# A change to a kernel

A Trainium2 kernel in raw Bass. Each change is traced through the code before it is run; then its result is given, and at the end why.

## The inputs

From the reference program:

~~~python
D_MODEL = 1024
BATCH = 1
SEQ = 256
DEPTH = 1
SB_HEADS = 8
SB_HEAD_DIM = 64
MLA_HEADS = 8
QK_NOPE_DIM = 64
QK_ROPE_DIM = 32
V_HEAD_DIM = 64
Q_LORA_RANK = 256
KV_LORA_RANK = 128
SB_WIDTH = SB_HEADS * SB_HEAD_DIM
MLA_WIDTH = MLA_HEADS * V_HEAD_DIM
D_MIX = SB_WIDTH + MLA_WIDTH
IN_COLS = 3 * SB_WIDTH + Q_LORA_RANK + KV_LORA_RANK + QK_ROPE_DIM
D_FF = 2816
CONV_WIDTH = 3
PLE_DIM = 256
Q_BLOCK = 128
ROPE_THETA = 10000.0
NORM_EPS = 1e-6
MAX_POS_OFFSET = 4096
CHUNK = 64
D_MIX_2 = D_MODEL
C_CONV = D_MIX_2 // 4
CONV_WIDTH_2 = 31
N_HEADS = 8
HEAD_DIM = 64
D_ATT = N_HEADS * HEAD_DIM
D_Q_LAT = 256
D_KV_LAT = 128
IDX_HEADS = 8
IDX_DIM = 64
TOPK_MAX = 256
C_POOL = D_MIX_2 // 4
POOL_WINDOWS = (2, 4, 8, 16)
POOL_GROUP = C_POOL // 4
N_GROUPS = 4
EXPERTS_PER_GROUP = 8
N_EXPERTS = N_GROUPS * EXPERTS_PER_GROUP
D_EXPERT = 512
MOE_BLOCK = 128
EPS = 1e-6
IN_SPLITS = (C_CONV, C_CONV, D_Q_LAT, D_KV_LAT, IDX_HEADS * IDX_DIM, IDX_DIM, IDX_HEADS, C_POOL)
def setup_inputs(seed=0):
    out = dict(first_inputs(seed))
    for name, value in second_inputs(seed + 1).items():
        if name != "x":
            out[name + "_2"] = value
    return out
def setup_inputs(seed=0):
    import zlib
    import numpy as np
    out = dict(_drawn_inputs(seed))
    spreads = {}
    factors = {'conv_b': 6.183,
     'g_ple_gate': 5.526,
     'b_ple_gate': 8.0,
     'norm1_g_2': 8.0,
     'conv_b_2': 52.749,
     'conv_ln_g_2': 8.0,
     'conv_ln_b_2': 50.986,
     'q_norm_g_2': 8.0,
     'kv_norm_g_2': 8.0,
     'w_uq_2': 3.159,
     'w_uk_2': 3.061,
     'pool_scale_2': 5.623,
     'norm2_g_2': 5.33,
     'router_g_b_2': 8.0,
     'router_e_b_2': 8.0}
    for name, (base, spread) in spreads.items():
        noise = np.random.default_rng([zlib.crc32(name.encode()), seed]).standard_normal(out[name].shape)
        drawn = base * np.exp(spread * noise) if base else spread * noise
        out[name] = __import__('jax').numpy.asarray(drawn.astype(out[name].dtype))
    for name, factor in factors.items():
        out[name] = (out[name] * factor).astype(out[name].dtype)
    return out
~~~

## The kernel

This version passes the check below. Parts that the changes do not touch are left out, as marked.

~~~python
import math
import concourse.bass as bass
from concourse import mybir
from contextlib import ExitStack
import numpy as np
F32 = mybir.dt.float32
I32 = mybir.dt.int32
ALU = mybir.AluOpType
ACT = mybir.ActivationFunctionType
AX = mybir.AxisListType
S = 256
NE = 32
RING = 6
SLOT = 4096
EPS = 1e-6
# ... lines 16 to 36 left out
class Queue:
    def __init__(self, sem, serial=False):
        self.sem, self.count, self.items, self.serial = sem, 0, [], serial
    def __call__(self, fn, *waits, inc=1):
        if self.serial and self.count:
            waits += ((self.sem, self.count),)
        self.items.append((waits, fn, self.sem if inc else None, 1))
        self.count += 1 if inc else 0
        return (self.sem, self.count)
    def dma(self, fn, sem, value, *waits):
        self.items.append((waits, fn, sem, 16))
        return (sem, value)
    def emit(self, eng):
        seen = {}
        def wait(w):
# ... lines 52 to 58 left out
            if v > seen.get(id(sem), 0):
                eng.wait_ge(sem, v)
                seen[id(sem)] = v
        for waits, fn, sem, by in self.items:
            for w in waits:
# ... lines 64 to 67 left out
            if sem is not None:
                ins.then_inc(sem, by)
def build(nc, A, out, dbg=None):
    with ExitStack() as ctx:
# ... lines 72 to 76 left out
        xT = sb("xT", [128, 2048])
        hT = sb("hT", [128, 2048])
        sq = sb("sq", [128, 2048])
        yT = sb("yT", [128, 2048])
        ar = sb("ar", [128, 17408])
# ... lines 82 to 84 left out
        rb = sb("rb", [128, 2, S])
        sd = sb("sd", [128, 2, S])
        misc = sb("misc", [128, 384])
        ps = ctx.enter_context(nc.psum_tensor("ps", [128, 8, 512], F32))
# ... lines 89 to 93 left out
        def load(name, dst, src):
            return sp.dma(lambda e: e.dma_start(dst, src), sem(f"s_{name}"), 16)
        def col(name, k=0, n=1):
            o = COL[name][0] + k
            return cols[:, o:o + n]
# ... lines 99 to 101 left out
        def tile(buf, k, o=0):
            return buf[:, o + k * S:o + (k + 1) * S]
        def bank(b, lo=0, hi=512):
            return ps[:, b, lo:hi]
# ... lines 106 to 108 left out
        class Slot:
            def __init__(self, src, n):
                i = turn[0] % RING
                turn[0] += 1
                self.i = i
                uses[i] += 1
                dst = ring[:, i * SLOT:i * SLOT + n]
                self.ready = sp.dma(lambda e: e.dma_start(dst, src), s_ring[i], 16 * uses[i], freed[i])
            def ap(self, lo, n):
                return ring[:, self.i * SLOT + lo:self.i * SLOT + lo + n]
            def free(self, token):
                freed[self.i] = token
        def stream(name, j, n=SLOT):
            return Slot(A[name][j][:, 0:n], n)
        read = [None] * 8
        nextb = [0]
        def take():
            b = nextb[0] % 8
            nextb[0] += 1
            return b
        def mm(o, l, r, start, stop, *waits, inc=0):
            return pe(lambda e: e.matmul(o, l, r, start=start, stop=stop, skip_group_check=True), *waits, inc=inc)
        def chain(o, pairs, *waits, first=True):
            n = len(pairs)
            for k, p in enumerate(pairs):
                t = mm(o, p[0], p[1], first and k == 0, k == n - 1, list(waits) if k == 0 else None,
                       p[2] if len(p) > 2 else None, inc=int(k == n - 1))
            return t
        def a_copy(o, i, *w, scale=1.0):
            return act(lambda e: e.activation(o, i, ACT.Copy, scale=scale), *w)
        def a_fn(o, i, f, *w, **kw):
            return act(lambda e: e.activation(o, i, f, **kw), *w)
        def v_copy(o, i, *w):
            return dve(lambda e: e.tensor_copy(o, i), *w)
        def v_tt(o, a, b, op, *w):
            return dve(lambda e: e.tensor_tensor(o, a, b, op), *w)
        def v_ts(o, a, s1, s2, op0, op1, *w):
            if op1 is None:
                return dve(lambda e: e.tensor_scalar(o, a, s1, None, op0), *w)
            return dve(lambda e: e.tensor_scalar(o, a, s1, s2, op0, op1), *w)
        def v_stt(o, a, s, b, op0, op1, *w):
            return dve(lambda e: e.scalar_tensor_tensor(out=o, in0=a, scalar=s, in1=b, op0=op0, op1=op1), *w)
        def p_tt(o, a, b, op, *w):
            return pool(lambda e: e.tensor_tensor(o, a, b, op), *w)
        def dump(name, ap, *waits):
            if dbg is not None:
                tk = sp.dma(lambda e: e.dma_start(dbg[name], ap), sem("sd_" + name), 16, *waits)
                for q in (pe, act, dve, pool):
                    q.items.append(((tk,), None, None, 0))
        d_x = load("x", xT[:, :], A["xT"])
        d_cols = load("cols", cols[:, :], A["cols"])
        d_con = load("con", con[:, :], A["con"])
        pos_i = sq[:, 1024:1024 + S].bitcast(I32)
        d_pos = load("pos", pos_i, A["pos"])
        ident, ntri, ones = cn("ident"), cn("ntri"), cn("ones")
        eps = misc[:, 0:1]
        t_eps = dve(lambda e: e.memset(misc[:, 0:1], EPS))
        t_half = dve(lambda e: e.memset(misc[:, 1:2], 0.0))
        def norm_scale(src, nt, dim, which, *waits):
            t = a_fn(sq[:, 0:nt * S], src, ACT.Square, *waits)
            b = take()
            t = chain(bank(b, 0, S), [(ones, tile(sq, k)) for k in range(nt)], t, read[b], d_con)
            r = rb[:, which, :]
            t = a_fn(sd[:, which, :], bank(b, 0, S), ACT.Sqrt, t, t_eps, bias=eps, scale=1.0 / dim)
            read[b] = t
            return r, dve(lambda e: e.reciprocal(r, sd[:, which, :]), t)
        def apply_norm(dst, src, gain, nt, r, t_r, *waits, at=0):
            out_t = []
# ... lines 177 to 191 stand in the diff
        qn, kvn, cosT, sinT, rt = 13824, 14336, 14592, 14848, 15104
        oT = hT
        t_qz = pool(lambda e: e.memset(ar[:, qz:qz + 2048], 0.0))
        R = slice(64, 96)
        pf, kk, an = ar[R, rt:rt + S], ar[R, rt + S:rt + 2 * S], ar[R, rt + 2 * S:rt + 3 * S]
        t = v_copy(pf, pos_i[R, :], d_pos)
        t = v_ts(pf, pf, con[R, CON["freq"][0]:CON["freq"][0] + 1], None, ALU.mult, None, t, d_con)
        t_ang = t
        C1, C2 = 6.28125, float(np.float32(round((2 * math.pi - 6.28125) * 2 ** 21) / 2 ** 21))
        C3 = 2 * math.pi - C1 - C2
        MAGIC = 12582912.0
        t_tab = []
        for name, add, dst in (("sin", 0.0, sinT), ("cos", 0.25, cosT)):
            t = v_ts(kk, pf, 1.0 / (2 * math.pi), add, ALU.mult, ALU.add, t, t_ang)
# ... lines 206 to 216 left out
        r, t_r = norm_scale(xT[:, :], 8, 1024, 0, d_x)
        th = apply_norm(hT, xT, lambda k: col("g_pre_mix", k), 8, r, t_r)
        def tiles_of(w, m, nt=8, ncol=512, width=128, src=None, toks=None, at=0):
            src, toks = (hT, th) if src is None else (src, toks)
            return [(w.ap(k * ncol + m, width), tile(src, k, at), toks[k]) for k in range(nt)]
        w = stream("win", 0)
        t_q = []
        for j in range(2):
# ... lines 225 to 227 left out
            for lo, hi, par in ((0, 64, 0), (64, 128, 1)):
                dst = ar[lo:hi, qz:qz + 2048].rearrange("p (m e t) -> p m e t", e=2, t=S)[:, 2 * j:2 * j + 2, par, :]
                src = ps[lo:hi, b, :].rearrange("p (m t) -> p m t", t=S)
# ... lines 231 to 254 left out
        chain(bank(bq, 0, S), tiles_of(w, 0, ncol=448), w.ready, read[bq])
        t1 = chain(bank(bq, S, 512), tiles_of(w, 128, ncol=448))
        chain(bank(bk, 0, S), tiles_of(w, 256, ncol=448), read[bk])
# ... lines 258 to 262 left out
        read[bq] = t1 = v_copy(lat[:, 0:512], bank(bq), t1)
        read[bk] = tk = v_copy(lat[:, 512:768], bank(bk, 0, S), t2)
# ... lines 265 to 268 left out
        read[bkr] = tb
# ... lines 270 to 275 left out
        def strict(ap, *w):
            v = ap.rearrange("p (h n) -> p h n", n=384)
            ts = []
# ... lines 279 to 284 left out
        def weighted(i, src, v, t_src, t_vv, obank):
            for par in range(2):
                h = 2 * i + par
                o = ps[64 * par:64 * par + 64, obank, (i % 2) * S:(i % 2) * S + S]
                mm(o, ar[:, v + 64 * h:v + 64 * h + 64], src[:, par * 384:par * 384 + 256], True, False,
                   t_src, t_vv, read[obank] if i % 2 == 0 else None)
                t = mm(o[:, 128:256], ar[:, v + 512 + 64 * h:v + 512 + 64 * h + 64], src[:, par * 384 + 256:par * 384 + 384],
                       False, True, inc=1)
            return t
        def two(b):
            return ps[:, b:b + 2, 0:384]
        def as2(ap):
            return ap.rearrange("p (h n) -> p h n", n=384)
# ... lines 298 to 304 stand in the diff
                mm(ps[:, b + par, 0:256], ar[:, k0:k0 + 128], ar[:, qz + S * h:qz + S * h + S], True, True,
                   read[b], read[b + 1], t_q, t_k)
                t = mm(ps[:, b + par, 256:384], ar[:, k0 + 128:k0 + 256], ar[:, qz + S * h + 128:qz + S * h + S],
                       False, True, inc=1)
            a, l = pair(sA, i), pair(sB, i)
            t_a = a_fn(as2(a), two(b), ACT.Abs, t, z_done.get(i - 2))
            t_a = a_fn(a, a, ACT.Exp, t_a, scale=-1.0)
            t_a = a_fn(l, a, ACT.Ln, t_a, c_done.get(i - 2), bias=1.0)
            z_done[i] = t_a
# ... lines 314 to 320 stand in the diff
                x = l[:, par * 384:par * 384 + 384]
                mm(o[:, 0:256], ntri, x[:, 0:256], False, False, t_sp)
                mm(o[:, 256:384], ntri, x[:, 256:384], False, False)
                t = mm(o[:, 128:256], nones, x[:, 256:384], False, True, inc=1)
            c_done[i] = t
            wt = pair(wT, i)
# ... lines 327 to 340 stand in the diff
        t_osb = []
        for j in range(2):
            read[OB[j]] = a_copy(oT[:, 512 * j:512 * j + 512], bank(OB[j]), pv_done[2 * j + 1])
            t_osb.append(read[OB[j]])
        dump("o_sb", oT[:, 0:1024], t_osb)
        nextb[0] = 0
        r, t_r = norm_scale(lat[:, 0:512], 2, 256, 0, t1, t_osb)
        t_qn = apply_norm(ar, lat, lambda k: col("g_q_lat", k), 2, r, t_r, at=qn)
        r, t_r = norm_scale(lat[:, 512:768], 1, 128, 1, tk)
        t_kvn = v_stt(ar[:, kvn:kvn + S], lat[:, 512:768], col("g_kv_lat"), r, ALU.mult, ALU.mult, t_r)
        w = stream("wqkv", 0, 3072)
# ... lines 352 to 387 left out
        def softmax_heads(score_pair, mask_pair, scale, v, t_vv, bufs, small):
            sbuf, pbuf = bufs
            turned, done = {}, {}
            ptok = {}
            def part1(i):
# ... lines 393 to 398 left out
                t1 = dve(lambda e: e.tensor_reduce(m[:, 0:2], s2[:, :, 0:128], AX.X, ALU.max), t, ptok.get(i - 2))
# ... lines 400 to 414 left out
            def part2(i):
                b = 4
                s = pair(sbuf, i)
                for par in range(2):
                    for n, lo in ((0, 0), (1, 128), (2, 256)):
                        x = s[:, par * 384 + lo:par * 384 + lo + 128]
                        o = ps[:, b + par, n * 128:n * 128 + 128]
                        t = pe(lambda e, x=x, o=o: e.transpose(o, x, ident), ptok[i], read[b], read[b + 1],
                               inc=int(par == 1 and n == 2))
# ... lines 424 to 444 left out
        def mla_mask(i, b, s, t, t_free):
            t = a_copy(as2(s), two(b), t, t_free)
            read[b] = read[b + 1] = t
            ts = []
            for par in range(2):
                x = s[:, par * 384:par * 384 + 384].rearrange("p (c t) -> p c t", t=128)[:, 0:3:2, :]
                ts.append(pool(lambda e, x=x: e.affine_select(out=x, in_=x, pattern=[[0, 2], [-1, 128]], base=0,
                               channel_multiplier=1, compare_op=ALU.is_ge, fill=OUTSIDE), t))
            return ts
        small = misc[:, 16:48]
        done = softmax_heads(mla_scores, mla_mask, 96 ** -0.5, vm, t_vm, (sA, wT), small)
        t_om = []
        for j in range(2):
            read[OB[j]] = a_copy(oT[:, 1024 + 512 * j:1024 + 512 * j + 512], bank(OB[j]), done[2 * j + 1])
            t_om.append(read[OB[j]])
        dump("o_mla", oT[:, 1024:2048], t_om)
        nextb[0] = 0
        r, t_r = norm_scale(oT[:, 0:1024], 4, 512, 0, t_osb)
        tg = apply_norm(hT, hT, lambda k: col("g_grp", k), 4, r, t_r)
# ... lines 464 to 471 stand in the diff
                    b = take()
                    chain(bank(b, 0, S), tiles_of(w, 256 * i, src=src, toks=toks), w.ready, read[b])
# ... lines 474 to 510 stand in the diff
        for j in range(11):
            w = stream("wup", j)
            bufs = []
            for half in range(2):
                b = FB[(2 * j + half) % 4]
                chain(bank(b, 0, S), tiles_of(w, 256 * half), w.ready, read[b])
                t = chain(bank(b, S, 512), tiles_of(w, 256 * half + 128))
                o = gv + 1024 * (j % 2) + 512 * half
                yu = []
                for i in range(2):
                    f = 2 * j + i + 22 * half
                    y, u = ar[:, o + S * i:o + S * i + S], ps[:, b, S * i:S * i + S]
                    t1 = a_fn(y, u, ACT.Identity, t, conv_prev[j % 2], d_cols, scale=col("conv_w", 88 + f),
                              bias=col("conv_b", f))
                    yu.append((f, y, u))
                t2 = [t1, t1]
                for d in (1, 2):
                    for i, (f, y, u) in enumerate(yu):
                        t2[i] = v_stt(y[:, d:S], u[:, 0:S - d], col("conv_w", 44 * (2 - d) + f), y[:, d:S],
                                      ALU.mult, ALU.add, t2[i])
                t1 = t2
                read[b] = t1
                bufs.append((ar[:, o:o + 512], t1))
            w.free(t)
            (g, tg_), (v, tv_) = bufs
            t1 = a_fn(g, g, ACT.Gelu_apprx_tanh, tg_)
# ... lines 537 to 546 stand in the diff
            for k in range(nk):
                for m in range(8):
# ... lines 549 to 559 stand in the diff
        w = stream("wple", 0, 2048)
        nextb[0] = 0
        t_e = []
        for i in range(4):
            b = take()
            for n in range(2):
                t = chain(bank(b, n * S, n * S + S), [(w.ap(k * 1024 + 256 * i + 128 * n, 128), tile(ar, k, pT)) for k in range(2)],
                          w.ready, d_p, read[b])
# ... lines 568 to 590 stand in the diff
                o.append(v_ts(tile(hT, k), tile(hT, k), mod[:, 8 * part_shift + k:8 * part_shift + k + 1], None, ALU.add, None, th[k]))
            return o
        up, cacc, ctmp = 0, 576, 1088
        qi, kiz, cqn, ckvn = 1600, 2624, 3136, 3648
        qu, qabs, vd, score, rel = 3904, 4928, 6976, 8000, 8384
        work, madd = 10432, 10816
        pu, p2, p4, p8, p16, pmx = 11200, 11744, 12288, 12832, 13104, 13376
        sA, wT = 13888, 15424
# ... lines 599 to 605 stand in the diff
        chain(bank(bv, S, 512), tiles_of(w, 128))
        chain(bank(bg, 0, S), tiles_of(w, 256), read[bg])
        t = chain(bank(bg, S, 512), tiles_of(w, 384))
        w.free(t)
        read[bg] = tg = a_fn(ar[:, ctmp:ctmp + 512], bank(bg), ACT.Sigmoid, t, t_x)
# ... lines 611 to 616 stand in the diff
            b = take()
            chain(bank(b, 0, S), tiles_of(w, 256 * j), w.ready, read[b])
            t = chain(bank(b, S, 512), tiles_of(w, 256 * j + 128))
            read[b] = a_copy(ar[:, qi + 512 * j:qi + 512 * j + 512], bank(b), t)
            t_qi.append(read[b])
        w.free(t)
        w = stream("win2", 2)
        bq, bk = take(), take()
        chain(bank(bq, 0, S), tiles_of(w, 0), w.ready, read[bq])
        t1 = chain(bank(bq, S, 512), tiles_of(w, 128))
        chain(bank(bk, 0, S), tiles_of(w, 256), read[bk])
        t = chain(bank(bk, S, 512), tiles_of(w, 384))
        w.free(t)
        read[bq] = t1 = a_copy(yT[:, 0:512], bank(bq), t1)
        tk = a_copy(yT[:, 512:768], bank(bk, 0, S), t)
        a_copy(ar[0:64, kiz:kiz + S], ps[0:64, bk, S:512], t, t_z2)
        read[bk] = t_ki = a_copy(ar[64:128, kiz + S:kiz + 512], ps[64:128, bk, S:512], t, t_z2)
        w = stream("win2", 3, 8 * 264)
        b = take()
        chain(bank(b, 0, S), tiles_of(w, 0, ncol=264), w.ready, read[b])
        t = chain(bank(b, S, 512), tiles_of(w, 128, ncol=264))
        puv = ar[:, pu:pu + 544].rearrange("p (c t) -> p c t", t=272)
        read[b] = t_pu = a_copy(puv[:, :, 16:272], bank(b).rearrange("p (c t) -> p c t", t=S), t, t_z3)
        b = take()
        for j in range(2):
            t = chain(ps[:, b, 8 * j:8 * j + 8],
                      [(hT[:, k * S + 128 * j:k * S + 128 * j + 128], w.ap(k * 264 + 256, 8), th[k]) for k in range(8)], read[b])
        w.free(t)
        wi = misc[:, 336:352]
        read[b] = t_wi = a_copy(wi, ps[:, b, 0:16], t)
        def pview(o, c):
            return ar[:, o:o + 272 * c].rearrange("p (c t) -> p c t", t=272)
        t2 = p_tt(pview(p2, 2)[:, :, 16:272], puv[:, :, 16:272], puv[:, :, 15:271], ALU.add, t_pu)
        t4 = p_tt(pview(p4, 2)[:, :, 16:272], pview(p2, 2)[:, :, 16:272], pview(p2, 2)[:, :, 14:270], ALU.add, t2)
        q4 = pview(p4, 2)[:, 1:2, :]
        t8 = p_tt(pview(p8, 1)[:, :, 16:272], q4[:, :, 16:272], q4[:, :, 12:268], ALU.add, t4)
        q8 = pview(p8, 1)
        t16 = p_tt(pview(p16, 1)[:, :, 16:272], q8[:, :, 16:272], q8[:, :, 8:264], ALU.add, t8)
        rc = CON["rcount"][0]
        tpm = []
        for lo, src, c in ((0, p2, 0), (64, p4, 0), (0, p8, 1), (64, p16, 1)):
            o = ar[lo:lo + 64, pmx + S * c:pmx + S * c + S]
            s_ = ar[lo:lo + 64, src + 16:src + 272]
            tpm.append(p_tt(o, s_, con[lo:lo + 64, rc + S * c:rc + S * c + S], ALU.mult, t16, d_con))
        pmv = ar[:, pmx:pmx + 512].rearrange("p (c t) -> p c t", t=S)
        t_pm = p_tt(pmv, pmv, puv[:, :, 16:272], ALU.subtract, tpm)
        r, t_r = norm_scale(yT[:, 0:512], 2, 256, 0, t1)
        t_cq = apply_norm(ar, yT, lambda k: col("q_norm", k), 2, r, t_r, at=cqn)
        r, t_r = norm_scale(yT[:, 512:768], 1, 128, 1, tk)
        t_ckv = v_stt(ar[:, ckvn:ckvn + S], yT[:, 512:768], col("kv_norm"), r, ALU.mult, ALU.mult, t_r)
# ... lines 667 to 693 left out
        t = v_ts(sc, sc, 512 ** -0.5, 0.0, ALU.mult, ALU.add, t_sc)
        far = ar[0:64, score:score + 384].rearrange("p (c t) -> p c t", t=64)[:, 1:6:4, :]
        t = dve(lambda e: e.memset(far, OUTSIDE), t)
        wk = ar[:, work:work + 384]
        t = v_copy(wk, sc, t)
        tw = [t, t]
        m8 = misc[:, 352:368]
        for rnd in range(8):
            for c, (lo, hi) in enumerate(((0, 128), (128, 384))):
                x, m = wk[:, lo:hi], m8[:, 8 * c:8 * c + 8]
                tw[c] = dve(lambda e, x=x, m=m: e.max(m, x), tw[c])
            for c, (lo, hi) in enumerate(((0, 128), (128, 384))):
                x, m = wk[:, lo:hi], m8[:, 8 * c:8 * c + 8]
# ... lines 707 to 734 stand in the diff
        for j in range(2):
            b = take()
            for n in range(2):
                t = chain(bank(b, n * S, n * S + S),
                          [(w.ap(UQ + k * 512 + 256 * j + 128 * n, 128), tile(ar, k, cqn), t_cq[k]) for k in range(2)], w.ready, read[b])
            read[b] = a_copy(ar[:, qu + 512 * j:qu + 512 * j + 512], bank(b), t)
            t_qu.append(read[b])
        for i in range(4):
            b = take()
            for par in range(2):
                h = 2 * i + par
                t = chain(bank(b, par * S, par * S + S), [(w.ap(UK + 128 * h, 128), tile(ar, i, qu), t_qu)], read[b])
            read[b] = a_copy(ar[:, qabs + 512 * i:qabs + 512 * i + 512], bank(b), t)
            t_qa.append(read[b])
        t_vd = []
        for j in range(2):
            b = take()
# ... lines 752 to 767 stand in the diff
                mm(ps[:, b + par, 0:128], ar[:, q:q + 128], ar[:, ckvn:ckvn + 128], True, True,
                   t_qa, t_ckv, read[b], read[b + 1])
                t = mm(ps[:, b + par, 128:384], ar[:, q + 128:q + 256], ar[:, ckvn:ckvn + 256], True, True, inc=1)
            return t
        def dsa_mask(i, b, s, t, t_free):
            m2 = ma.rearrange("p (o n) -> p o n", o=1).broadcast_to([128, 2, 384])
# ... lines 774 to 780 stand in the diff
            t_at.append(read[OB[j]])
        dump("y_att", yT[:, 512:1536], t_at)
# ... lines 783 to 797 stand in the diff
                      [(hT[:, k * S + 128 * j:k * S + 128 * j + 128], rw[:, 36 * k:36 * k + 36], th[k]) for k in range(8)], read[b], t_rw)
        go = 0
        lg = ar[:, go:go + 72].rearrange("p (j n) -> p j n", n=36)
        rbias = col("router_b", 0, 36).rearrange("p (o n) -> p o n", o=1).broadcast_to([128, 2, 36])
        read[b] = t = v_tt(lg, ps[:, b, 0:72].rearrange("p (j n) -> p j n", n=36), rbias, ALU.add, t, done[3], tt)
        def alloc(n):
            nonlocal go
            o = ar[:, go:go + 2 * n].rearrange("p (j n) -> p j n", n=n)
            go += 2 * n
            return o
# ... lines 808 to 813 left out
        def softmax_small(x, n, t):
# ... lines 815 to 819 left out
            t1 = dve(lambda e: e.tensor_reduce(s_[:, :, 0], d, AX.X, ALU.add), t)
            t1 = dve(lambda e: e.reciprocal(s_, s_), t1)
            return d, v_tt(d, d, bc(s_, n), ALU.mult, t1)
        def first_max(p, n, t):
            m, t = rmax(p, t)
            k = alloc(n)
            t1 = v_tt(k, p, bc(m, n), ALU.is_equal, t)
            rv = cn("rev")[:, 0:n].rearrange("p (o n) -> p o n", o=1).broadcast_to([128, 2, n])
            t1 = v_tt(k, k, rv, ALU.mult, t1)
            m2, t1 = rmax(k, t1)
# ... lines 830 to 835 left out
        for g in range(4):
# ... lines 837 to 840 left out
            else:
                t1 = v_tt(tmp, x, bc(s_, 8), ALU.mult, t, t_el)
# ... lines 843 to 848 left out
        m2, oh2, t = first_max(rest, 8, t)
        den = alloc(1)
        t1 = v_tt(den, m1, m2, ALU.add, t)
        t1 = dve(lambda e: e.reciprocal(den, den), t1)
        t1 = v_tt(den, den, gmax, ALU.mult, t1)
# ... lines 854 to 876 left out
        for n, b in enumerate(hb):
            for c in range(4):
                k = 4 * (n % 2) + c
                x = hT[:, k * S + 128 * (n // 2):k * S + 128 * (n // 2) + 128]
                t = pe(lambda e, b=b, c=c, x=x: e.transpose(ps[:, b, 128 * c:128 * c + 128], x, ident), read[b], th[k],
                       inc=int(c == 3))
# ... lines 883 to 892 left out
        for lo, hi in ((0, 4), (4, 32)):
# ... lines 894 to 900 left out
        read[rk] = t
# ... lines 902 to 914 left out
        def gather(g):
            lo = 0 if g == 0 else 4
# ... lines 917 to 931 left out
        for g in range(NE // 4):
            x0 = xg + 1024 * (g % 2)
            for hbk in range(2):
                for s_ in range(4):
                    w = stream("exps", 12 * g + 4 * hbk + s_)
                    for kk_ in range(2):
                        k = 2 * s_ + kk_
                        for q in range(4):
                            t = mm(ps[32 * q:32 * q + 32, hbk, :], ar[:, x0 + 128 * k + 32 * q:x0 + 128 * k + 32 * q + 32],
                                   w.ap(1024 * q + 512 * kk_, 512), k == 0, k == 7, w.ready, t_xg[g], read[hbk],
                                   inc=int(kk_ == 1 and q == 3))
# ... lines 943 to 984 left out
        tt = add_experts(t)
# ... lines 986 to 988 left out
        def overflow(pe, act, dve, sp):
# ... lines 990 to 996 left out
            def omm(o, l, r, start, stop, *waits, inc=0):
                return pe(lambda e: e.matmul(o, l, r, start=start, stop=stop, skip_group_check=True), *waits, inc=inc)
# ... lines 999 to 1007 left out
            for ex in range(NE):
# ... lines 1009 to 1030 left out
                for m in range(4):
# ... lines 1032 to 1034 left out
                    t1 = act(lambda e, s2=s2, m=m, c=c: e.activation(s2, ps[:, m // 2, c:c + S], ACT.Silu), hs, t_sl[0])
                    rd[m // 2] = t1
                    t1 = dve(lambda e, s2=s2, a_=a_, m=m, c=c: e.tensor_tensor(a_, s2, ps[:, 2 + m // 2, c:c + S], ALU.mult), t1, t_a2[p])
# ... lines 1038 to 1075 left out
        r, t_r = norm_scale(xT[:, :], 8, 1024, 0, tt)
        tt = apply_norm(yT, xT, lambda k: col("final_g", k), 8, r, t_r)
# ... lines 1078 to 1099 left out
def _rows(w):
    k, n = w.shape
    return w.reshape(k // 128, 128, n).transpose(1, 0, 2)
# ... lines 1103 to 1108 left out
def lay_out(I):
    L = {k: np.asarray(v) for k, v in I.items()}
# ... lines 1111 to 1113 left out
    A = {}
# ... lines 1115 to 1161 left out
    A["wup"] = _slots([np.concatenate([w[:, 256 * i:256 * i + 256], w[:, 2816 + 256 * i:2816 + 256 * i + 256]], 1) for i in range(11)])
    A["wdown"] = _slots([L["w_down"][512 * i:512 * i + 512] for i in range(6)])
    A["wple"] = _slots([L["w_ple"]])
    A["wgate"] = _slots([L["w_ple_gate"][:, 0:512], L["w_ple_gate"][:, 512:1024]])
    A["modw"] = _slots([L["mod_w_2"][:, 512 * i:512 * i + 512] for i in range(12)])
    w = L["w_in_2"]
    ki = w[:, 1408:1472]
    A["win2"] = _slots([w[:, 0:512], w[:, 896:1408], np.concatenate([w[:, 512:896], ki, ki], 1),
                        np.concatenate([w[:, 1480:1736], w[:, 1472:1480]], 1)])
    sm = np.zeros((1, 128, SLOT), np.float32)
    sm[0, :, 0:1024] = _rows(L["w_uq_2"].reshape(256, 512)).reshape(128, -1)
    uk = L["w_uk_2"]
    for h in range(8):
        sm[0, 64 * (h % 2):64 * (h % 2) + 64, 1024 + 128 * h:1024 + 128 * h + 128] = uk[:, h, :].T
# ... lines 1176 to 1183 stand in the diff
    for i, nm in enumerate(("exp_w1_2", "exp_w3_2")):
        w = L[nm].reshape(NE // 4, 4, 4, 2, 128, 512)
        ex[:, 4 * i:4 * i + 4] = w.transpose(0, 2, 4, 1, 3, 5).reshape(NE // 4, 4, 128, 4, 1024)
    ex[:, 8:12] = L["exp_w2_2"].reshape(NE // 4, 4, 4, 128, 1024).transpose(0, 2, 3, 1, 4)
    A["exps"] = ex.reshape(3 * NE, 128, SLOT)
    return A
def kernel(**inputs):
    import concourse.bacc as _bacc
    from concourse.bass_utils import run_bass_kernel_spmd as _run
    nc = _bacc.Bacc("TRN2", target_bir_lowering=False, num_devices=1)
    arrays, aps = {}, {}
    for name, a in lay_out(inputs).items():
        a = np.ascontiguousarray(a)
# ... lines 1197 to 1203 left out
~~~

## The check

Each version is built for the chip and then run in the instruction-level simulator with its race detector on. The run must end, and the outputs must be finite and agree with the reference within bounds. A version can fail by a data race, a semaphore race, a deadlock, NaN or inf, wrong values, a read of memory that it has not written, or a refusal by the build. The simulator fills memory that was never written with NaN and refuses most reads of bytes that still belong to an earlier tile. The race detector takes semaphore waits and drains, with what follows from them, as order. Queue order serves between TensorE's matmuls and transposes, except in the row-tile case below; on another engine it does not order a compute instruction's write after an earlier compute instruction's read, whatever the distance. It also counts as data races, when nothing orders them, two engines on one PSUM bank and 32-partition quadrant, reads included; two matmuls from different row tiles of one tiling mode into one bank and quadrant; and two Pool instructions in which different Q7 cores both read or both write the same 16 partitions, the cores being counted from each operand's start partition. A wait on an engine's compute instruction covers its earlier compute instructions. Most reads of SBUF or PSUM bytes last written under another tensor's name are refused, padding included.

## Change 1, to the kernel above

~~~diff
--- before.py
+++ after.py
@@ -177,15 +177,33 @@
             for k in range(nt):
                 out_t.append(v_stt(tile(dst, k, at), tile(src, k), gain(k), r, ALU.mult, ALU.mult, t_r, d_cols, *waits))
             return out_t
-        def residual(src_banks, gain, t_src):
-            ts = []
+        class Norm:
+            def __init__(self, which, b):
+                self.which, self.b, self.n, self.t = which, b, 0, None
+                a_fn(misc[:, 2:3], eps, ACT.Sqrt, t_eps)
+            def square(self, i, src, *waits):
+                return a_fn(sq[:, i * 512:(i + 1) * 512], src, ACT.Square, self.t if i == 0 else None, *waits)
+            def add(self, i, tok):
+                for n in range(2):
+                    k = 2 * i + n
+                    self.t = mm(bank(self.b, 0, S), ones, tile(sq, k), k == 0, k == 7, tok, read[self.b] if k == 0 else None,
+                                d_con, inc=int(n == 1))
+            def end(self):
+                r, d = rb[:, self.which, :], sd[:, self.which, :]
+                read[self.b] = t = a_fn(d, bank(self.b, 0, S), ACT.Sqrt, self.t, t_eps, bias=eps, scale=1.0 / 1024)
+                return r, dve(lambda e: e.reciprocal(r, d), t)
+        def residual(src_banks, gain, r, t_r, nb):
+            nx = Norm(1, nb)
+            out = []
             for i, b in enumerate(src_banks):
-                t = a_copy(yT[:, i * 512:(i + 1) * 512], bank(b), t_src[i])
+                for n in range(2):
+                    t = v_stt(tile(yT, 2 * i + n), bank(b, n * S, n * S + S), gain(2 * i + n), r, ALU.mult, ALU.mult, t_r, d_cols)
                 read[b] = t
-                ts.append(t)
-            r, t_r = norm_scale(yT[:, :], 8, 1024, 0, ts)
-            tt = apply_norm(yT, yT, gain, 8, r, t_r)
-            return v_tt(xT[:, :], xT[:, :], yT[:, :], ALU.add, tt)
+                o, y = xT[:, i * 512:(i + 1) * 512], yT[:, i * 512:(i + 1) * 512]
+                t = p_tt(o, o, y, ALU.add, t)
+                out.append(t)
+                nx.add(i, nx.square(i, o, t))
+            return out, nx.end()
         qz, kT, vS = 0, 2048, 3072
         sA, sB, wT = 4096, 5632, 7168
         qm, km, vm = 8704, 10752, 12800
@@ -298,7 +316,7 @@
         z_done, c_done, w_done, pv_done, exp_done = {}, {}, {}, {}, {}
         t_ob = []
         def sb_scores(i):
-            b = 2 * (i % 3)
+            b = 2 * (i % 2)
             for par in range(2):
                 h = 2 * i + par
                 k0 = kT + S * i
@@ -314,7 +332,7 @@
             t_s = v_stt(as2(l), two(b), 0.0, as2(l), ALU.max, ALU.add, t_a)
             return strict(l, t_s)
         def sb_weights(i, t_sp):
-            b = 2 * (i % 3)
+            b = 2 * (i % 2)
             l = pair(sB, i)
             for par in range(2):
                 o = ps[:, b + par, :]
@@ -327,14 +345,37 @@
             t = a_fn(as2(wt), two(b), ACT.Exp, t, pv_done.get(i - 2))
             read[b] = read[b + 1] = t
             w_done[i] = strict(wt, t)
+        cond, modp = 16384, 16640
+        t_c0 = pool(lambda e: e.memset(ar[:, cond:cond + 256], 0.0))
+        t_c1 = a_fn(ar[:, cond:cond + 256].rearrange("p (k n) -> p k n", n=32)[:, :, 0], col("c", 0, 8), ACT.Silu, t_c0, d_cols)
+        mod = misc[:, 256:304]
+        t_mod = []
+        def mod_slot(j):
+            w = stream("modw", j)
+            b, mb = 4, 5
+            for k in range(8):
+                q = 32 * (k % 4)
+                t = mm(ps[q:q + 32, b, :], ar[:, cond + 32 * k:cond + 32 * k + 32], w.ap(k * 512, 512), k < 4, k >= 4,
+                       w.ready, t_c1, read[b], inc=int(k == 7))
+            w.free(t)
+            p = ar[:, modp:modp + 512]
+            read[b] = t = v_copy(p, bank(b), t, t_mod[-2] if len(t_mod) > 1 else None)
+            for i in range(4):
+                t = mm(ps[:, mb, i:i + 1], p[:, 128 * i:128 * i + 128], ones[:, 0:1], True, True,
+                       t, read[mb], inc=int(i == 3))
+            t_mod.append(t)
+            read[mb] = t = v_tt(mod[:, 4 * j:4 * j + 4], ps[:, mb, 0:4], col("mod_b", 4 * j, 4), ALU.add, t, d_cols)
+            t_mod.append(t)
         nones = misc[:, 128:256]
         t_no = dve(lambda e: e.memset(misc[:, 128:256], -1.0))
         t_sps = {}
         for i in range(6):
             if i < 4:
                 t_sps[i] = sb_scores(i)
+            mod_slot(2 * i)
             if 1 <= i < 5:
                 sb_weights(i - 1, [t_sps[i - 1], t_no, d_con])
+            mod_slot(2 * i + 1)
             if i >= 2:
                 j = i - 2
                 pv_done[j] = weighted(j, pair(wT, j), vS, w_done[j], t_v, OB[j // 2])
@@ -464,8 +505,8 @@
         r, t_r = norm_scale(oT[:, 1024:2048], 4, 512, 1, t_om)
         for k in range(4, 8):
             tg.append(v_stt(tile(hT, k), tile(hT, k), col("g_grp", k), r, ALU.mult, ALU.mult, t_r))
-        def project(name, src, toks, ncolslots=2):
-            banks, ts = [], []
+        def project(name, src, toks, norm=None):
+            banks, ts, sqd = [], [], None
             for j in range(2):
                 w = stream(name, j)
                 for i in range(2):
@@ -474,37 +515,21 @@
                     t = chain(bank(b, S, 512), tiles_of(w, 256 * i + 128, src=src, toks=toks))
                     banks.append(b)
                     ts.append(t)
+                    if norm is not None:
+                        if sqd is not None:
+                            norm.add(2 * j + i - 1, sqd)
+                        sqd = norm.square(2 * j + i, bank(b), t)
                 w.free(t)
+            if norm is not None:
+                norm.add(3, sqd)
             return banks, ts
-        banks, ts = project("wo", hT, tg)
-        t_x = residual(banks, lambda k: col("g_post_mix", k), ts)
+        nm = Norm(0, 7)
+        banks, ts = project("wo", hT, tg, nm)
+        r, t_r = nm.end()
+        t_x, (r, t_r) = residual(banks, lambda k: col("g_post_mix", k), r, t_r, 6)
         dump("x1", xT[:, :], t_x)
-        r, t_r = norm_scale(xT[:, :], 8, 1024, 0, t_x)
         th = apply_norm(hT, xT, lambda k: col("g_pre_ffn", k), 8, r, t_r)
         fT, gv = 0, 5632
-        cond = 10752
-        t_c0 = dve(lambda e: e.memset(ar[:, cond:cond + 256], 0.0), done[3])
-        t_c1 = a_fn(ar[:, cond:cond + 256].rearrange("p (k n) -> p k n", n=32)[:, :, 0], col("c", 0, 8), ACT.Silu, t_c0, d_cols)
-        modp = 11008
-        t_modp = [None, None]
-        MB = 3
-        mod = misc[:, 256:304]
-        t_mod_mm = None
-        def mod_slot(j):
-            nonlocal t_mod_mm
-            w = stream("modw", j)
-            b = 2
-            for k in range(8):
-                q = 32 * (k % 4)
-                t = mm(ps[q:q + 32, b, :], ar[:, cond + 32 * k:cond + 32 * k + 32], w.ap(k * 512, 512), k < 4, k >= 4,
-                       w.ready, t_c1, read[b], inc=int(k == 7))
-            w.free(t)
-            p = ar[:, modp + 512 * (j % 2):modp + 512 * (j % 2) + 512]
-            read[b] = t = a_copy(p, bank(b), t, t_modp[j % 2])
-            for i in range(4):
-                t_mod_mm = mm(ps[:, MB, 4 * j + i:4 * j + i + 1], p[:, 128 * i:128 * i + 128], ones[:, 0:1], True, True,
-                              t, read[MB], inc=int(i == 3))
-            t_modp[j % 2] = t_mod_mm
         t_f = []
         FB = (0, 1, 4, 5)
         conv_prev = [None, None]
@@ -537,10 +562,8 @@
             t1 = v_tt(ar[:, fT + 512 * j:fT + 512 * j + 512], g, v, ALU.mult, t1, tv_)
             conv_prev[j % 2] = t1
             t_f += [t1, t1]
-            mod_slot(j)
-        mod_slot(11)
-        t_mod = read[MB] = v_tt(mod, ps[:, MB, 0:48], col("mod_b", 0, 48), ALU.add, t_mod_mm, d_cols)
         DB = (4, 5, 6, 7)
+        nm, sqd = Norm(0, 0), []
         for j in range(6):
             nk = 4 if j < 5 else 2
             w = stream("wdown", j, nk * 1024)
@@ -549,11 +572,15 @@
                     f = 4 * j + k
                     t = mm(ps[:, DB[m // 2], (m % 2) * S:(m % 2) * S + S], w.ap(k * 1024 + 128 * m, 128), tile(ar, f, fT),
                            f == 0 and m % 2 == 0, f == 21, w.ready, t_f[f], read[DB[m // 2]],
-                           inc=int(k == nk - 1 and m == 7))
+                           inc=int((k == nk - 1 and m == 7) or (f == 21 and m % 2 == 1)))
+                    if f == 21 and m % 2 == 1:
+                        sqd.append(nm.square(m // 2, bank(DB[m // 2]), t))
             w.free(t)
-        t_x = residual(DB, lambda k: col("g_post_ffn", k), [t] * 4)
+        for i in range(4):
+            nm.add(i, sqd[i])
+        r, t_r = nm.end()
+        t_x, (r, t_r) = residual(DB, lambda k: col("g_post_ffn", k), r, t_r, 1)
         dump("x2", xT[:, :], t_x)
-        r, t_r = norm_scale(xT[:, :], 8, 1024, 0, t_x)
         th = apply_norm(hT, xT, lambda k: col("g_ple_gate", k), 8, r, t_r)
         pT, eT = 0, 512
         d_p = sp.dma(lambda e: e.dma_start(ar[:, pT:pT + 512], A["pT"]), sem("s_p"), 16, t)
@@ -568,23 +595,42 @@
             read[b] = a_copy(ar[:, eT + 512 * i:eT + 512 * i + 512], bank(b), t)
             t_e.append(read[b])
         w.free(t)
-        banks, ts = project("wgate", hT, th)
-        tt = []
-        for i, b in enumerate(banks):
+        nm = Norm(0, 5)
+        banks, ts, sqd, tts = [], [], None, []
+        for j in range(2):
+            w = stream("wgate", j)
+            for i in range(2):
+                b = take() % 4
+                chain(bank(b, 0, S), tiles_of(w, 256 * i), w.ready, read[b])
+                t = chain(bank(b, S, 512), tiles_of(w, 256 * i + 128))
+                c = 2 * j + i
+                for n in range(2):
+                    t1 = a_fn(tile(yT, 2 * c + n), bank(b, n * S, n * S + S), ACT.Sigmoid, t, bias=col("b_ple_gate", 2 * c + n))
+                read[b] = t1
+                y = yT[:, 512 * c:512 * c + 512]
+                t1 = v_tt(y, y, ar[:, eT + 512 * c:eT + 512 * c + 512], ALU.mult, t1, t_e[c])
+                tts.append(t1)
+                if sqd is not None:
+                    nm.add(c - 1, sqd)
+                sqd = nm.square(c, y, t1)
+            w.free(t)
+        nm.add(3, sqd)
+        r, t_r = nm.end()
+        nx, t_x = Norm(1, 6), []
+        for i in range(4):
             for n in range(2):
                 k = 2 * i + n
-                t = a_fn(tile(yT, k), bank(b, n * S, n * S + S), ACT.Sigmoid, ts[i], bias=col("b_ple_gate", k))
-            read[b] = t
-            tt.append(v_tt(yT[:, 512 * i:512 * i + 512], yT[:, 512 * i:512 * i + 512], ar[:, eT + 512 * i:eT + 512 * i + 512],
-                           ALU.mult, t, t_e[i]))
-        r, t_r = norm_scale(yT[:, :], 8, 1024, 0, tt)
-        tt = apply_norm(yT, yT, lambda k: col("g_post_ple", k), 8, r, t_r)
-        t_x = v_tt(xT[:, :], xT[:, :], yT[:, :], ALU.add, tt)
+                t = v_stt(tile(yT, k), tile(yT, k), col("g_post_ple", k), r, ALU.mult, ALU.mult, t_r, tts)
+            o, y = xT[:, i * 512:(i + 1) * 512], yT[:, i * 512:(i + 1) * 512]
+            t = p_tt(o, o, y, ALU.add, t)
+            t_x.append(t)
+            nx.add(i, nx.square(i, o, t))
+        r_x = nx.end()
         dump("x3", xT[:, :], t_x)
-        def modulated(part_scale, part_shift, gain, t_x):
+        def modulated(part_scale, part_shift, gain, r_x):
             gc = misc[:, 320:328]
             t_g = v_stt(gc, mod[:, 8 * part_scale:8 * part_scale + 8], 1.0, col(gain, 0, 8), ALU.add, ALU.mult, t_mod)
-            r, t_r = norm_scale(xT[:, :], 8, 1024, 0, t_x)
+            r, t_r = r_x
             th = apply_norm(hT, xT, lambda k: gc[:, k:k + 1], 8, r, t_r, t_g)
             o = []
             for k in range(8):
@@ -599,7 +645,7 @@
         t_z = pool(lambda e: e.memset(ar[:, up:up + 576], 0.0), t_x)
         t_z2 = pool(lambda e: e.memset(ar[:, kiz:kiz + 512], 0.0), t_x)
         t_z3 = pool(lambda e: e.memset(ar[:, pu:pu + 2176], 0.0), t_x)
-        th = modulated(1, 0, "norm1_g", t_x)
+        th = modulated(1, 0, "norm1_g", r_x)
         w = stream("win2", 0)
         bv, bg = take(), take()
         chain(bank(bv, 0, S), tiles_of(w, 0), w.ready, read[bv])
@@ -611,6 +657,16 @@
         upad = ar[:, up:up + 572].rearrange("p (c t) -> p c t", t=286)
         read[bv] = t_u = v_tt(upad[:, :, 30:286], bank(bv).rearrange("p (c t) -> p c t", t=S),
                               ar[:, ctmp:ctmp + 512].rearrange("p (c t) -> p c t", t=S), ALU.mult, tg, t, t_z)
+        tcv = [None, None]
+        for c in range(2):
+            o = ar[:, cacc + S * c:cacc + S * c + S]
+            tcv[c] = pool(lambda e, c=c, o=o: e.tensor_scalar(o, upad[:, c, 0:S], col("conv_k2", 31 * c), col("conv_b2", c),
+                                                              ALU.mult, ALU.add), t_u, d_cols)
+        for k in range(1, 31):
+            for c in range(2):
+                o = ar[:, cacc + S * c:cacc + S * c + S]
+                tcv[c] = pool(lambda e, c=c, k=k, o=o: e.scalar_tensor_tensor(
+                    out=o, in0=upad[:, c, k:k + S], scalar=col("conv_k2", 31 * c + k), in1=o, op0=ALU.mult, op1=ALU.add))
         w = stream("win2", 1)
         t_qi = []
         for j in range(2):
@@ -707,28 +763,7 @@
                 tw[c] = dve(lambda e, x=x, m=m: e.match_replace(x, m, x, GONE), tw[c])
         ma = ar[:, madd:madd + 384]
         t_ma = v_ts(ma, wk, -3.3e38, -BIG, ALU.is_ge, ALU.mult, tw)
-        def cview(o):
-            return ar[:, o:o + 512]
-        tcv = [None, None]
-        for c in range(2):
-            o = ar[:, cacc + S * c:cacc + S * c + S]
-            tcv[c] = v_ts(o, upad[:, c, 0:S], col("conv_k2", 31 * c), col("conv_b2", c), ALU.mult, ALU.add, t_u)
-        for k in range(1, 31):
-            for c in range(2):
-                o = ar[:, cacc + S * c:cacc + S * c + S]
-                tcv[c] = v_stt(o, upad[:, c, k:k + S], col("conv_k2", 31 * c + k), o, ALU.mult, ALU.add, tcv[c])
-        b = 6
-        t = chain(bank(b, 0, S), [(ones, tile(ar, k, cacc)) for k in range(2)], tcv, read[b])
-        read[b] = t = a_copy(rb[:, 0, :], bank(b, 0, S), t, t_cq, scale=1.0 / 256)
-        tds = [v_tt(tile(ar, c, cacc), tile(ar, c, cacc), rb[:, 0, :], ALU.subtract, t) for c in range(2)]
-        r, t_r = norm_scale(ar[:, cacc:cacc + 512], 2, 256, 1, tds, t_ckv)
-        tds = [v_tt(tile(ar, c, cacc), tile(ar, c, cacc), r, ALU.mult, t_r) for c in range(2)]
-        t_mix = []
-        for c in range(2):
-            t_mix.append(a_fn(tile(yT, c), tile(ar, c, cacc), ACT.Silu, tds[c], t_cq, t_ckv,
-                              scale=col("ln_g", c), bias=col("ln_b", c)))
-        dump("y_conv", yT[:, 0:512], t_mix)
-        UQ, UK, UV, PW, RW = 0, 1024, 2048, 2560, 2816
+        UQ, UK, UV, RW = 0, 1024, 2048, 2560
         w = stream("wsm2", 0, 3104)
         nextb[0] = 0
         t_qu, t_qa = [], []
@@ -752,16 +787,10 @@
             t = chain(bank(b), [(ar[:, ckvn + 128 * j:ckvn + 128 * j + 128], w.ap(UV, 512), t_ckv)], read[b])
             read[b] = v_copy(ar[:, vd + 512 * j:vd + 512 * j + 512], bank(b), t)
             t_vd.append(read[b])
-        b = take()
-        for c in range(2):
-            t = chain(bank(b, S * c, S * c + S), [(w.ap(PW + 128 * c, 128), tile(ar, c, pmx), t_pm)], read[b])
-        for c in range(2):
-            t_p = a_fn(tile(yT, 6 + c), bank(b, S * c, S * c + S), ACT.Copy, t, scale=col("pool_scale", c))
-        read[b] = t_p
-        dump("y_pool", yT[:, 1536:2048], t_p)
-        rw = ar[:, rel + 1536:rel + 1536 + 288]
-        t_rw = v_copy(rw, w.ap(RW, 288), w.ready)
+        rw = ar[:, rel + 1536:rel + 1536 + 544]
+        t_rw = v_copy(rw, w.ap(RW, 544), w.ready)
         w.free([t, t_rw])
+        pw = ar[:, rel + 1536 + 288:rel + 1536 + 544]
         def dsa_scores(i, b):
             for par in range(2):
                 q = qabs + S * (2 * i + par)
@@ -774,7 +803,27 @@
             t = v_tt(as2(s), two(b), m2, ALU.add, t, t_free, t_ma)
             read[b] = read[b + 1] = t
             return t
+        t_mix = []
+        def conv_norm():
+            b = 6
+            t = chain(bank(b, 0, S), [(ones, tile(ar, k, cacc)) for k in range(2)], tcv, read[b])
+            read[b] = t = a_copy(rb[:, 0, :], bank(b, 0, S), t, t_cq, scale=1.0 / 256)
+            tds = [v_tt(tile(ar, c, cacc), tile(ar, c, cacc), rb[:, 0, :], ALU.subtract, t) for c in range(2)]
+            r, t_r = norm_scale(ar[:, cacc:cacc + 512], 2, 256, 1, tds, t_ckv)
+            tds = [v_tt(tile(ar, c, cacc), tile(ar, c, cacc), r, ALU.mult, t_r) for c in range(2)]
+            for c in range(2):
+                t_mix.append(a_fn(tile(yT, c), tile(ar, c, cacc), ACT.Silu, tds[c], t_cq, t_ckv,
+                                  scale=col("ln_g", c), bias=col("ln_b", c)))
+            dump("y_conv", yT[:, 0:512], t_mix)
         done = softmax_heads(dsa_scores, dsa_mask, 0.125, vd, t_vd, (sA, wT), small)
+        b = take()
+        for c in range(2):
+            t = chain(bank(b, S * c, S * c + S), [(pw[:, 128 * c:128 * c + 128], tile(ar, c, pmx), t_pm)], t_rw, read[b])
+        for c in range(2):
+            t_p = a_fn(tile(yT, 6 + c), bank(b, S * c, S * c + S), ACT.Copy, t, scale=col("pool_scale", c))
+        read[b] = t_p
+        dump("y_pool", yT[:, 1536:2048], t_p)
+        conv_norm()
         t_at = []
         for j in range(2):
             read[OB[j]] = a_copy(yT[:, 512 + 512 * j:1024 + 512 * j], bank(OB[j]), done[2 * j + 1])
@@ -783,15 +832,17 @@
         nextb[0] = 0
         toks = [t_mix[0], t_mix[1], t_at[0], t_at[0], t_at[1], t_at[1], t_p, t_p]
         banks, ts = project("wout2", yT, toks)
-        tt = []
+        nx, tt = Norm(1, take()), []
         for i, b in enumerate(banks):
             for n in range(2):
                 k = 2 * i + n
                 tt.append(v_stt(tile(xT, k), bank(b, n * S, n * S + S), mod[:, 16 + k:17 + k], tile(xT, k), ALU.mult, ALU.add, ts[i], t_mod))
             read[b] = tt[-1]
+            nx.add(i, nx.square(i, xT[:, i * 512:(i + 1) * 512], tt))
+        r_x = nx.end()
         t_x = tt
         dump("x4", xT[:, :], t_x)
-        th = modulated(4, 3, "norm2_g", t_x)
+        th = modulated(4, 3, "norm2_g", r_x)
         b = take()
         for j in range(2):
             t = chain(ps[:, b, 36 * j:36 * j + 36],
@@ -1176,8 +1227,8 @@
     sm[0, :, 2048:2560] = L["w_uv_2"].reshape(128, 512)
     for g in range(4):
         lo = 64 * (g % 2)
-        sm[0, lo:lo + 64, 2560 + 128 * (g // 2) + lo:2560 + 128 * (g // 2) + lo + 64] = L["pool_w_2"][g]
-    sm[0, :, 2816:3104] = _rows(np.concatenate([L["router_g_w_2"], L["router_e_w_2"].reshape(1024, 32)], 1)).reshape(128, -1)
+        sm[0, lo:lo + 64, 2848 + 128 * (g // 2) + lo:2848 + 128 * (g // 2) + lo + 64] = L["pool_w_2"][g]
+    sm[0, :, 2560:2848] = _rows(np.concatenate([L["router_g_w_2"], L["router_e_w_2"].reshape(1024, 32)], 1)).reshape(128, -1)
     A["wsm2"] = sm
     A["wout2"] = _slots([L["w_out_2"][:, 0:512], L["w_out_2"][:, 512:1024]])
     ex = np.empty((NE // 4, 12, 128, 4, 1024), np.float32)
~~~

### Trace

1. Inventory, in the order of the diff.
- `residual` is split over DVE and Pool. Class `Norm` writes `sq`, `misc[:, 2:3]`, one PSUM bank, `rb` and `sd`.
- `sb_scores` and `sb_weights` go from three bank pairs to two.
- `mod_slot` moves into the attention loop: `ar` 16384..17152, banks 4 and 5, `misc` 256..304.
- `project` takes a norm. The wo part uses `Norm(0, 7)`, then bank 6.
- The old mod code goes. `wdown` uses `Norm(0, 0)`, then bank 1.
- `wgate` is written inline with `take() % 4`, bank 5, then bank 6.
- `modulated` takes a ready `r_x`.
- The 31-tap convolution moves from DVE to Pool.
- The conv block leaves its old place. `wsm2` is laid out with RW at 2560 and PW at 2848.
- `rw` grows from 288 to 544 columns, and `pw` is a view of it.
- `conv_norm` and the pool projection run after `softmax_heads`. wout2 feeds a `Norm`.

2. `Norm` on `wo`. Two `norm_scale` calls take banks 0 and 1, so `project` takes 2 to 5, and the norm owns bank 7. `square(0)` has `self.t` None. Can it overwrite `sq` under an older matmul? It waits for the project chain's PE token, and a wait on an engine's compute instruction covers its earlier compute instructions. The next norm's first square waits for a Pool token that follows `t_r`, hence `nm.end()`, hence the last add. Closed by those tokens.

3. Residual. DVE reads bank b after `t_r`, and that token follows every ACT square of the same bank. `p_tt` waits for the later of the two v_stt tokens and touches SBUF only, which GpSimd may do. Ordered.

4. Stick-breaking banks. Step i=2 writes banks 0 and 1 again; `sb_weights(0)` ran at step 1 and set `read[0]` and `read[1]`, on which the scores wait. At i=3 banks 2 and 3 are likewise covered by weights(1). `mod_slot` uses 4 and 5, now free of scores.

5. `mod_slot`. j=0: eight matmuls go to column tiles q=0,32,64,96 of bank 4, start for k<4. They share all rows, so no row tiles differ. `v_copy` of `p` waits for `t_mod[-2]`, the previous slot's last matmul (list order: matmul, add). j=11 is the same. Bank 5 waits for `read[mb]`. Six steps of two slots give 12 slots and 48 columns. The extent 16640+512=17152 is inside 17408. Whether an omitted line uses 16384..17152 in this phase is not visible.

6. `wdown`. Only f=21 (j=5, k=1) squares: m=1,3,5,7 carry increments, and each bank is complete by then. The final `t` is the m=7 matmul, so the `pT` DMA over `fT` still waits for the last reader. Fine.

7. `wgate`. `take()` yields 4..7, so banks 0..3. The chain waits on `read[b]` from the embedding copies. Banks 5 and 6 were last read by DVE in the residual, and `add` waits on `read[self.b]`. Ordered.

8. Pool convolution. `tensor_scalar` waits for `t_u, d_cols`; the 60 following instructions pass no wait, though each reads the `o` an earlier one wrote. Does anything order them? Only `serial=True` on the Pool queue would, through `waits += ((self.sem, self.count),)`. The line that builds `pool` is left out, so this stays open.

9. Is the DVE queue serial? Its constructor is left out too. The top-k loop interleaves two chains with explicit `tw[c]`, and the removed DVE convolution interleaved two with `tcv[c]`; the FFN taps do it with `t2[i]`. Such interleaving and such tokens serve only a queue that does not wait for its own previous instruction. DVE is therefore most likely not serial.

10. Sizes around `rw`. `rel` is 8384, so `rw` starts at 8384+1536=9920. Formerly it ended at 9920+288=10208. Now it ends at 9920+544=10464. `work` starts at 10432, so `ar[:, 10432:10464]` is common to `rw` and `wk = ar[:, work:work + 384]`.

11. Who touches these 32 columns? `t_ma = v_ts(ma, wk, -3.3e38, ...)` on DVE reads them last. Later on DVE, `t_rw = v_copy(rw, w.ap(RW, 544), w.ready)` writes them, waiting for the `wsm2` DMA alone. Does another path carry `t_ma`?
- The two `vd` copies between them wait for PE chains, which wait on `t_ckv` and `read[b]`.
- The takes from `nextb[0] = 0` are 2+4+2, so `vd` uses banks 6 and 7, whose readers precede the top-k.
- `t_qu` and `t_qa` come from ACT copies of chains on `t_cq`.
- `dsa_mask` does wait on `t_ma`, but it is issued after `t_rw`.
No printed wait covers it. DVE queue order does not order a write after an earlier read for the detector. The Trainium skill's VectorE page likewise says that the pipeline DRAIN is not a data fence between same-engine instructions. This is an unordered read and write of SBUF.

12. Values in the overlap: `wk` is dead after `t_ma`, so the layout is harmless apart from order. `pw` columns 288..544 match 2848..3104 in `lay_out`, and RW matches 2560.

13. `conv_norm` after `softmax_heads`. It has `b = 6` and writes `bank(6, 0, S)` with start. The heads' outputs sit in `OB`, copied only afterwards by `a_copy(..., bank(OB[j]), done[2 * j + 1])`. The definition of `OB` is left out, but the passing version kept scores in banks 0..5 while `weighted` filled both `OB` banks, which leaves 6 and 7. `read[6]` predates the heads, so nothing protects the sums. The ones product overwrites heads of that bank, and `t_at` copies column sums of the convolution as attention. PE writes are queue ordered, and ACT has waited for the conv chain, so this shows as finite wrong values at the end and not as a race.

14. The pool projection: `take()` gives bank 0, `norm_scale` bank 1, both behind their readers. wout2 restarts at 0 and its norm takes the fifth bank. `nx.square` waits for `tt`. No fault there.

15. Weighing. Two faults stand: the unordered `wk` read against the wider `rw` write (step 11), and bank 6 overwritten before its evacuation (step 13). An unserialised Pool chain would be a third, of the first kind. The race detector reports during the run, before outputs are compared, so the data race should be met first. Should DVE be serial after all, wrong values follow instead. The forecast is a data race.

Verdict before the run: it fails with a data race (chance of passing: 4 in 100).

### Result

The version was refused by the build.

~~~text
ValueError: I-10389: Engine Pool is invalid for TensorScalarPtr instruction. Must be DVE. A scalar_tensor_tensor runs only on the Vector engine (DVE), and the compiler refuses the program. Use nc.vector.scalar_tensor_tensor
  line 1145, in build: @block.gpsimd
  line 1147, in _: pool.emit(e)
  line 67, in emit: ins = fn(eng)
  line 668, in <lambda>: tcv[c] = pool(lambda e, c=c, k=k, o=o: e.scalar_tensor_tensor(
~~~

## Trying a fix

The message refuses `scalar_tensor_tensor` on Pool: that form runs on DVE only. Line 668 is the tap loop that change 1 moved; the two seeding `pool` `tensor_scalar` calls were emitted before it and were not refused. A repair keeps Pool but splits each tap into a `tensor_scalar` product and a `p_tt` add. It uses two scratch tiles and a token per link, since the product tile is also reused. `ctmp` fits: its printed reader produced `t_u`, for which the seeds wait. No other printed Pool call uses the refused form. Two faults behind the refusal are mended as well. Step 11: the write of `rw` reaches 10464, over `wk` from 10432, so it must wait for `t_ma`. Step 13: `b = 6` in `conv_norm` likely holds unsaved head sums, so it must take a free bank.

~~~diff
--- before.py
+++ after.py
@@ -666,6 +666,8 @@
             for c in range(2):
                 o = ar[:, cacc + S * c:cacc + S * c + S]
-                tcv[c] = pool(lambda e, c=c, k=k, o=o: e.scalar_tensor_tensor(
-                    out=o, in0=upad[:, c, k:k + S], scalar=col("conv_k2", 31 * c + k), in1=o, op0=ALU.mult, op1=ALU.add))
+                y = ar[:, ctmp + S * c:ctmp + S * c + S]
+                tp = pool(lambda e, c=c, k=k, y=y: e.tensor_scalar(y, upad[:, c, k:k + S], col("conv_k2", 31 * c + k), None,
+                                                                   ALU.mult), tcv[c])
+                tcv[c] = p_tt(o, o, y, ALU.add, tp)
         w = stream("win2", 1)
         t_qi = []
@@ -789,5 +791,5 @@
             t_vd.append(read[b])
         rw = ar[:, rel + 1536:rel + 1536 + 544]
-        t_rw = v_copy(rw, w.ap(RW, 544), w.ready)
+        t_rw = v_copy(rw, w.ap(RW, 544), w.ready, t_ma)
         w.free([t, t_rw])
         pw = ar[:, rel + 1536 + 288:rel + 1536 + 544]
@@ -806,5 +808,5 @@
         t_mix = []
         def conv_norm():
-            b = 6
+            b = take()
             t = chain(bank(b, 0, S), [(ones, tile(ar, k, cacc)) for k in range(2)], tcv, read[b])
             read[b] = t = a_copy(rb[:, 0, :], bank(b, 0, S), t, t_cq, scale=1.0 / 256)
~~~

Pool now gets only forms that it accepted or already ran, and `tp` and `tcv[c]` order every product and sum. `ctmp` covers 1088 to 1600, ending where `qi` begins. After the pool projection on bank 0, `conv_norm` takes bank 1 and its norm bank 2, both behind `read`. The wait on `t_ma` orders the 32 shared columns. The risks are a left-out use of `ctmp` and some other unordered access among the many moved parts. A pass is more likely than not. Chance of passing: 70 in 100.

The patched version passed the check.

The run confirms that the split taps build and that all three edits together pass; the patched version was not run on a chip. The patch cures the refusal and keeps the convolution on Pool, at two instructions per tap and with `ctmp` in use longer. "only forms that it accepted or already ran" is too wide: no earlier printed Pool call is a `tensor_scalar` with `None`. The wait on `t_ma` and the move off bank 6, a guess at the left-out `OB`, were not tested alone. Copying `t_at` before `conv_norm()` would also serve bank 6.

## Why change 1 failed

The deciding rule comes from the message: an operation has to be one that the builder accepts on the engine whose queue it is given to. Before the change the taps went through `v_stt`, which issues on `dve`, so the rule was kept.

`Queue.__call__` only stores the lambda, and the operation is checked when `emit` runs it. The first refused item is therefore likely k=1, c=0. None of the 60 items (30 taps, 2 halves) would be legal on Pool.

On a chip. The build refuses this version, so no program exists and nothing reaches a chip.

The trace in hindsight. Step 8 went wrong. It counted "the 60 following instructions" and asked only what orders them, assuming that Pool accepts the operation. The printed code gave a hint: the only helper for it, `v_stt`, goes to `dve`, while the Pool helper `p_tt` issues only `tensor_tensor`. Step 3 did ask about the engine, but only for that add. A firm refusal needed knowledge of the builder.

Step 15 ranked a race first, although the build comes before any simulation.

Step 9 inferred a non-serial DVE queue from coding style, which does not prove it, and no run settles it. Step 8's possible Pool race does not arise in the patched version: it passes a token at each tap, so its taps are ordered whether or not the Pool queue is serial.

Step 11's overlap at columns 10432 to 10464 and step 13's early write to bank 6 never ran unmended. The patched version keeps the overlap but makes the write wait for `t_ma`, and it takes another bank in `conv_norm`. Its pass does not show that either would have failed.

To carry over. When a change moves an instruction to another engine's queue, check first that the builder accepts that operation on that engine, before its waits. Here `tensor_tensor` is accepted on Pool and `scalar_tensor_tensor` is not.
